# A change to a kernel

A Trainium2 kernel in raw Bass. Each change is traced through the code before it is run; then its result is given, and at the end why.

## The inputs

From the reference program:

~~~python
D_MODEL = 1024
BATCH = 1
SEQ = 256
DEPTH = 2
N_A_LAYERS = DEPTH // 2
N_B_LAYERS = DEPTH - N_A_LAYERS
D_FF = 2816
RWKV_HEAD = 64
RWKV_HEADS = D_MODEL // RWKV_HEAD
LORA_DECAY = 64
LORA_AAA = 64
LORA_GATE = 160
RWKV_LN_EPS = 64e-5
N_SHIFT_MIX = 6
DIFF_HEAD = 64
DIFF_HEADS = D_MODEL // (2 * DIFF_HEAD)
DIFF_V_HEAD = 2 * DIFF_HEAD
Q_BLOCK = 128
NORM_EPS = 1e-6
SUBLN_EPS = 1e-5
DEPTH_2 = 1
CHUNK = 64
HEAD_DIM = 64
RMS_EPS = 1e-6
NEG_INF = -1e30
SWA_Q_HEADS = 8
SWA_KV_HEADS = 2
SWA_GROUP = SWA_Q_HEADS // SWA_KV_HEADS
SWA_WINDOW = 128
SWA_WINDOW_CHUNKS = SWA_WINDOW // CHUNK
SWA_KEYS = (SWA_WINDOW_CHUNKS + 1) * CHUNK
SWA_WIDTH = SWA_Q_HEADS * HEAD_DIM
SWA_KV_WIDTH = SWA_KV_HEADS * HEAD_DIM
SB_HEADS = 8
SB_WIDTH = SB_HEADS * HEAD_DIM
SB_BLOCK = 128
N_BRANCHES = 2
IN_WIDTH = SWA_WIDTH + 2 * SWA_KV_WIDTH + 3 * SB_WIDTH + N_BRANCHES * D_MODEL
PEER_HEADS = 8
PEER_N_KEYS = 128
PEER_N_EXPERTS = PEER_N_KEYS * PEER_N_KEYS
PEER_QUERY_DIM = 256
def setup_inputs(seed=0):
    out = dict(first_inputs(seed))
    for name, value in second_inputs(seed + 1).items():
        if name != "x":
            out[name + "_2"] = value
    return out
def setup_inputs(seed=0):
    import zlib
    import numpy as np
    out = dict(_drawn_inputs(seed))
    spreads = {}
    factors = {'mix_norm': 2.719,
     'rwkv_w1': 4.083,
     'rwkv_w2': 4.118,
     'rwkv_a0': 2.799,
     'rwkv_k_k': 5.094,
     'rwkv_k_a': 4.238,
     'rwkv_ln_g': 4.64,
     'rwkv_ln_b': 3.757,
     'kv_norm': 3.61,
     'k_norm': 4.727,
     'diff_q_norm': 4.956,
     'diff_subln': 5.141,
     'mix_norm_gain_2': 3.862,
     'gate_bias_2': 2.985,
     'swa_q_gain_2': 8.0,
     'swa_k_gain_2': 8.0,
     'swa_sinks_2': 6.143,
     'ffn_norm_gain_2': 15.98}
    for name, (base, spread) in spreads.items():
        noise = np.random.default_rng([zlib.crc32(name.encode()), seed]).standard_normal(out[name].shape)
        drawn = base * np.exp(spread * noise) if base else spread * noise
        out[name] = jnp.asarray(drawn.astype(out[name].dtype))
    for name, factor in factors.items():
        out[name] = (out[name] * factor).astype(out[name].dtype)
    return out
~~~

## The kernel

This version passes the check below. Parts that the changes do not touch are left out, as marked.

~~~python
import math
from contextlib import ExitStack
import numpy as np
import concourse.bass as bass
import concourse.mybir as mybir
from concourse.alu_op_type import AluOpType as ALU
F32 = mybir.dt.float32
F32R = mybir.dt.float32r
U32 = mybir.dt.uint32
ACT = mybir.ActivationFunctionType
AX = mybir.AxisListType
P = 128
T = 256
TB = T // P
D = 1024
KC = D // P
# ... lines 17 to 21 left out
SLOTS = 3
# ... lines 23 to 33 left out
COLS = [("ffn_norm", 4 * KC), ("mix_norm", 2 * KC), ("mu", 6 * KC), ("w0", KC), ("a0", KC), ("k_k", KC),
        ("k_a", KC), ("r_k", KC), ("kv_norm", KC), ("mix_gain_2", KC), ("ffn_gain_2", KC),
        ("subln", 1), ("k_norm", 1), ("q_norm", 1), ("swa_q", 1), ("swa_k", 1)]
CONSTS = [("ident", P), ("iota", P), ("strict", P), ("upto", P), ("pairT", P), ("level", LEVELS * P),
          ("headsel", KC * HEADS), ("headspread", KC * P), ("scan_keep", P), ("causal_dist", 3 * P),
# ... lines 39 to 45 left out
    out, at = {}, 0
# ... lines 47 to 56 left out
def ffn_tile(f, what):
    if what == "down":
        return min(3 * f + 4, FFN_TILES - 1)
    return (0 if f == 0 else 3 * f - 1) + (what == "up")
# ... lines 61 to 63 left out
    def mark(self, *keys, by=1):
        self.count += by
        for key in keys:
            self.values[key] = self.count
        return self.semaphore, by
    def at(self, key):
        return self.semaphore, self.values[key] if key in self.values else self.first_time()
# ... lines 71 to 87 left out
def col(k, name, n=0, size=KC):
    a = COL_AT[name][0] + n * size
    return k.cols[:, a:a + size]
def tile_source(k, n):
# ... lines 92 to 98 left out
    for f in range(FC):
        for what, source in (("gate", 0), ("up", 1)):
# ... lines 101 to 111 left out
def split_high(k, upto):
    scalar = k.scalar
    while k.high_at < min(upto, N_TILES):
        n = k.high_at
        scalar.wait_ge(*k.landed[n % RAW_SLOTS].at(n))
        if n >= SLOTS:
            scalar.wait_ge(*k.tile_used.at(n - SLOTS))
        scalar.activation(k.high[:, n % SLOTS, :], k.raw[:, n % RAW_SLOTS, :], ACT.Copy).then_inc(
            *k.tile_high_made.mark(n))
        k.high_at += 1
def split_low(k, upto):
    vector = k.vector
    while k.low_at < min(upto, N_TILES):
        n = k.low_at
        if not on_pool(n):
            vector.wait_ge(*k.tile_high_made.at(n))
            vector.tensor_tensor(k.low[:, n % SLOTS, :], k.raw[:, n % RAW_SLOTS, :],
                                 k.high[:, n % SLOTS, :].bitcast(F32), ALU.subtract).then_inc(*k.tile_low_made.mark(n))
        k.low_at += 1
def split_low_on_pool(k, upto):
    pool = k.pool
    while k.pool_low_at < min(upto, N_TILES):
        n = k.pool_low_at
        if on_pool(n):
            pool.wait_ge(*k.tile_high_made.at(n))
            pool.tensor_tensor(k.low[:, n % SLOTS, :], k.raw[:, n % RAW_SLOTS, :],
                               k.high[:, n % SLOTS, :].bitcast(F32), ALU.subtract).then_inc(*k.pool_low_made.mark(n))
        k.pool_low_at += 1
def take(k):
    n = k.taken
    k.taken += 1
    k.tensor.wait_ge(*low_made(k, n))
    return n, (k.high[:, n % SLOTS, :], k.low[:, n % SLOTS, :])
def bank(k, name, emptied, key):
    b = k.bank_order[k.bank_turn % len(k.bank_order)]
    k.bank_turn += 1
    if k.bank_emptied[b]:
        before, at = k.bank_emptied[b]
        k.tensor.wait_ge(*before.at(at))
    k.bank_emptied[b] = (emptied, key)
    k.bank_of[name] = b
    return k.psum[:, b, :]
def use_banks(k, banks):
    k.bank_order, k.bank_turn = list(banks), 0
def result(k, name):
    return k.psum[:, k.bank_of.get(name, 0), :]
# ... lines 158 to 161 left out
def part(pair, *index):
    return (pair[0][index], pair[1][index])
EVERY = slice(None)
def block(tb):
    return slice(tb * P, (tb + 1) * P)
def half_of(n):
    return slice(n * BANK, (n + 1) * BANK)
def feature_major(k, ps, src, ready=None):
    n, pair = take(k)
    pair = tuple(t.rearrange("p (k n) -> p k n", k=KC) for t in pair)
    for c in range(KC):
        if ready:
            ready(c)
# ... lines 175 to 180 stand in the diff
        ps = bank(k, (stage, g), k.features_out, (stage, g))
        feature_major(k, ps[:, 0:T], src, ready)
        feature_major(k, ps[:, T:2 * T], src)
        ready = None
def tensor_tokens(k, stage, src, out, ready=None, chunks=KC, first=0, width=BANK, after={}):
    at, end = FIRST[stage]
    rows = TILE // width
    for g in range((end - at) * rows // chunks):
        ps = [bank(k, (stage, tb, g), out, (stage, tb, g)) for tb in range(TB)]
        for c0 in range(0, chunks, rows):
            n, pair = take(k)
            pair = tuple(t.rearrange("p (k n) -> p k n", k=rows) for t in pair)
            for tb in range(TB):
                for c in range(rows):
                    if ready:
                        ready(tb, first + c0 + c)
                    ins = products(k, ps[tb][:, 0:width], part(src, EVERY, first + c0 + c, block(tb)),
                                   part(pair, EVERY, c, EVERY), c0 + c == 0, c0 + c == chunks - 1)
            ins.then_inc(*k.tile_used.mark(n))
        ready = None
        if g in after:
            after[g]()
def turn(k, ps, src, n=4):
    for c in range(n):
        ins = k.tensor.transpose(ps[:, c * P:(c + 1) * P], src[:, c * P:(c + 1) * P], k.ident)
# ... lines 206 to 209 left out
    after = NORMS[s]
    return k.x_loaded[tb].at("x") if after is None else k.x_updated.at((after, tb, 1))
def scalar_norm(k, s, xn, whole, ahead, parts=True):
# ... lines 213 to 217 left out
    split_high(k, ahead)
    scalar.wait_ge(*k.root_made.at((s, 1)))
    scalar.activation(xn[:, 1, :], k.x[:, 1, :], ACT.Copy, scale=k.small[:, 1:2]).then_inc(
        *k.scaled_by_scalar.mark((s, 1)))
    for tb in range(TB if parts else 0):
        for half in range(2):
            scalar.wait_ge(*k.gain_applied.at((s, tb, half)))
            scalar.activation(k.hT[0][:, 4 * half:4 * half + 4, block(tb)], whole[:, 4 * half:4 * half + 4, block(tb)],
                              ACT.Copy).then_inc(*k.h_high_made.mark((s, tb, half)))
def vector_norm(k, s, xn, whole, gain, ahead, parts=True):
    vector = k.vector
    for tb in range(TB):
        ss = k.small[:, tb:tb + 1]
        vector.wait_ge(*k.squares_summed.at((s, tb)))
        vector.tensor_scalar(ss, ss, 1.0 / D, 1e-6, ALU.mult, ALU.add).then_inc(*k.mean_made.mark((s, tb)))
# ... lines 233 to 235 left out
    split_low(k, ahead)
    pieces = [(tb, half) for tb in range(TB) for half in range(2)]
    def low(tb, half):
        chunks = slice(4 * half, 4 * half + 4)
        vector.wait_ge(*k.h_high_made.at((s, tb, half)))
        vector.tensor_tensor(k.hT[1][:, chunks, block(tb)], whole[:, chunks, block(tb)],
                             k.hT[0][:, chunks, block(tb)].bitcast(F32), ALU.subtract).then_inc(
                                 *k.h_low_made.mark((s, tb, half)))
    for i, (tb, half) in enumerate(pieces):
# ... lines 245 to 249 left out
        if i and parts:
            low(*pieces[i - 1])
    if parts:
        low(*pieces[-1])
# ... lines 254 to 259 left out
def tensor_norm(k, s, xn):
    tensor = k.tensor
    for tb in range(TB):
        tensor.wait_ge(*(k.scaled_by_scalar if tb else k.scaled_by_vector).at((s, tb)))
        for half in range(2):
            ps = bank(k, ("norm", s, tb, half), k.gain_applied, (s, tb, half))
            turn(k, ps, xn[:, tb, half_of(half)]).then_inc(*k.x_turned.mark((s, tb, half)))
def h_by_feature(k, s):
    def ready(c):
        if c % 4 == 0:
            k.tensor.wait_ge(*k.h_low_made.at((s, 1, c // 4)))
    return ready
def h_by_token(k, s):
    def ready(tb, c):
        if c % 4 == 0:
            k.tensor.wait_ge(*k.h_low_made.at((s, tb, c // 4)))
    return ready
def vector_add(k, stage, tile):
    vector = k.vector
    for g in range(2):
        split_low(k, tile(g) + SLOTS)
        for tb in range(TB):
            vector.wait_ge(*k.tile_used.at(tile(g)))
            xs = k.x[:, tb, half_of(g)]
            vector.tensor_tensor(xs, result(k, (stage, tb, g)), xs, ALU.add).then_inc(
                *k.x_updated.mark((stage, tb, g), (NAMED_AFTER[stage], tb, g)))
NAMED_AFTER = {"w_o": "rwkv", "diff_w_o": "diff", "w_out": "mix2"}
def tensor_ffn(k, s):
    tensor, r = k.tensor, k.room[s]
    use_banks(k, range(4, 8))
    tensor_norm(k, s, tm(r["norm"][:, 1, :]))
    ready = h_by_feature(k, s)
    def down(f):
        n, pair = take(k)
        for b in range(4 if f == 0 else 0):
            if k.bank_emptied[b]:
                before, key = k.bank_emptied[b]
                tensor.wait_ge(*before.at(key))
        tensor.wait_ge(*k.hidden_low_made.at((s, f)))
        for tb in range(TB):
            still = part((r["hidden_high"], r["hidden_low"]), EVERY, f % 3, block(tb))
            for half in range(2):
# ... lines 302 to 310 stand in the diff
    for tb in range(TB):
        for half in range(2):
            k.bank_emptied[2 * tb + half] = (k.x_updated, (s, tb, half))
    use_banks(k, range(8))
def scalar_ffn(k, s):
    scalar, r, base = k.scalar, k.room[s], FIRST[s][0]
    norm = r["norm"]
# ... lines 318 to 326 stand in the diff
            scalar.wait_ge(*k.tile_used.at(base + ffn_tile(f - 3, "down")))
        scalar.activation(r["hidden_high"][:, f % 3, :], r["act"][:, f % 3, 0, :], ACT.Copy).then_inc(
            *k.hidden_high_made.mark((s, f)))
    split_high(k, base + FFN_TILES - 1 + SLOTS)
def vector_ffn(k, s, gain):
    vector, r, base = k.vector, k.room[s], FIRST[s][0]
    norm = r["norm"]
# ... lines 334 to 342 stand in the diff
        vector.tensor_tensor(r["hidden_low"][:, n, :], r["act"][:, n, 0, :], r["hidden_high"][:, n, :].bitcast(F32),
                             ALU.subtract).then_inc(*k.hidden_low_made.mark((s, f)))
    last = base + FFN_TILES - 1
    split_low(k, last + SLOTS)
    vector.wait_ge(*k.tile_used.at(last))
    for tb in range(TB):
        for half in range(2):
            xs = k.x[:, tb, half_of(half)]
            vector.scalar_tensor_tensor(out=xs, in0=k.psum[:, 2 * tb + half, :], scalar=0.5, in1=xs, op0=ALU.mult,
                                        op1=ALU.add).then_inc(*k.x_updated.mark((s, tb, half)))
def rwkv_rooms(k):
    r = k.room["rwkv"]
    u = lambda i: r["arena"][:, i, :]
    late = r["late"]
    r.update(
        h=fm(u(0)), dx=fm(u(14)), whole=[fm(u(1)), fm(u(6))], xn=tm(u(9)), rT=fm(u(2)), kT=fm(u(3)), aT=fm(u(4)),
        sig=u(5), v_tok=tm(u(6)), g_tok=tm(u(7)), kk=fm(u(8)),
        w_in=u(10)[:, 0:KC * P].rearrange("p (k n) -> p k n", n=P),
        w_g1=u(11)[:, 0:KC * 160].rearrange("p (k n) -> p k n", n=160), w_lo=u(12)[0:64, :], w_g2=u(13),
# ... lines 362 to 364 left out
        rate=u(14), rk=fm(u(13)), inverse_norm=u(10)[0:HEADS, 0:T], sel=u(0)[:, 0:KC * HEADS].rearrange(
# ... lines 366 to 381 left out
    at = (2 * (c // 4) + h) * 4 + c % 4
# ... lines 383 to 385 left out
def sync_rwkv(k, when):
    sync, r, A = k.sync, k.room["rwkv"], k.A
    if when == "first":
        sync.wait_ge(*k.tile_used.at(FIRST["ffn00"][1] - 1))
        for name, dst, src in (
                ("w_in", r["u"](10)[:, 0:KC * P], A["lora_in"]), ("g1", r["u"](11)[:, 0:KC * 160], A["g1"]),
# ... lines 392 to 399 left out
    if when == "select":
        sync.wait_ge(*k.mixed.at((2, 1)))
        a, b = CONST_AT["headsel"]
        sync.dma_start(r["u"](0)[:, 0:KC * HEADS], A["consts"][:, a:b]).then_inc(
# ... lines 404 to 414 left out
def tensor_rwkv(k):
# ... lines 416 to 418 left out
    def low_rank(name, n, weights, width):
        ps = bank(k, name, k.lora_hidden, name)
        tensor.wait_ge(*k.mixed.at((n, 1)))
        for c in range(KC):
            ins = tensor.matmul(ps[0:width, 0:T], weights(c), r["whole"][MIXED[n]][:, c, :], start=(c == 0),
                                stop=(c == KC - 1))
# ... lines 425 to 432 left out
    for name, what, at in (("lora_w", r["hidden_w"], 0), ("lora_a", r["hidden_a"], D)):
        tensor.wait_ge(*k.lora_hidden.at(name))
        for c in range(0, KC, 2):
            ps = bank(k, (name, c), k.lora_out, (name, c))
# ... lines 437 to 442 left out
    for tb in range(TB):
        for g in range(2):
            ps = bank(k, ("g", tb, g), k.g_out, (tb, g))
# ... lines 446 to 453 left out
    for g in range(4):
        ps = bank(k, ("w_r", g), k.features_out, ("w_r", g))
        feature_major(k, ps[:, 0:T], k.hT, mix_ready(0) if g == 0 else None)
        feature_major(k, ps[:, T:2 * T], k.hT)
        if g == 2:
            ps = bank(k, "norms", k.key_norm, "largest")
            tensor.wait_ge(*k.key_squared.at(1))
            tensor.wait_ge(*k.loaded["headsel"].at("headspread"))
            for c in range(KC):
                ins = tensor.matmul(ps[0:HEADS, 0:T], r["sel"][:, c, :], r["square"][:, c * T:(c + 1) * T], start=(c == 0),
                                    stop=(c == KC - 1))
            ins.then_inc(*k.norms_summed.mark("norms"))
    def spread_norms(c):
        ps = bank(k, ("spread", c), k.key_normed, c)
# ... lines 468 to 471 left out
    at = FIRST["w_v"][0]
    for g in range(2):
        ps = [bank(k, ("w_v", tb, g), k.v_out, ("w_v", tb, g)) for tb in range(TB)]
        for c0 in range(0, KC, 2):
            n, pair = take(k)
# ... lines 477 to 480 left out
            for tb in range(TB):
                for c in range(2):
                    ins = products(k, ps[tb], part(other, EVERY, c0 + c, block(tb)), part(pair, EVERY, c, EVERY),
                                   c0 + c == 0, c0 + c == KC - 1)
            ins.then_inc(*k.tile_used.mark(n))
# ... lines 486 to 490 left out
    ps = bank(k, "bonus", k.scaled, "bonus")
    tensor.wait_ge(*k.rk_made.at("rk"))
    tensor.wait_ge(*k.key_norm.at("bonus_sel"))
    for tb in range(TB):
        for c in range(KC):
            ins = tensor.matmul(ps[:, tb * HEADS:(tb + 1) * HEADS], r["rk"][:, c, block(tb)], r["sel"][:, c, :],
                                start=(c == 0), stop=(c == KC - 1))
    ins.then_inc(*k.bonus_done.mark("bonus"))
    tensor.wait_ge(*k.scaled.at("b"))
    for name, src in (("b", r["b_s"]), ("k", r["k_s"])):
        for i, c0 in enumerate((0, 4)):
            ps = bank(k, ("tok", name, i), k.tokens_out, (name, i))
# ... lines 503 to 515 left out
    tensor_tokens(k, "w_o", k.hT, k.x_updated, y_ready)
def tensor_turn_y(k, tb, half):
    r = k.room["rwkv"]
    ps = bank(k, ("turned y", tb, half), k.y_low_made, (tb, half))
# ... lines 520 to 522 left out
def tensor_scan(k, tb):
# ... lines 524 to 526 left out
    for gg in range(2):
        for kind, lhs, rhs in KINDS:
            ps = [bank(k, (kind, tb, 2 * gg + h), k.masked, (kind, tb, 2 * gg + h)) for h in range(2)]
# ... lines 530 to 534 left out
    def per_head(name, half, terms, emptied):
        ps = bank(k, (name, tb, half), emptied, (name, tb, half))
# ... lines 537 to 550 left out
    for n in range(1, LEVELS):
        for g in range(4):
            ps = bank(k, ("X", tb, n, g), k.inverted, ("X", tb, n, g))
# ... lines 554 to 562 left out
        for g in range(4):
            ps = bank(k, ("TIT", tb, n, g), k.inverted, ("TIT", tb, n, g))
# ... lines 565 to 568 left out
            if n < LEVELS - 1:
                ps = bank(k, ("TI", tb, n, g), k.inverted, ("TI", tb, n, g))
# ... lines 571 to 581 left out
    if not tb:
        ps = bank(k, "state", k.state_made, "S0")
# ... lines 584 to 593 left out
def vector_rwkv(k):
# ... lines 595 to 601 left out
    def mix(n, half):
        whole, mu = r["whole"][MIXED[n]], col(k, "mu", n)
        for c in range(4 * half, 4 * half + 4):
            ins = vector.scalar_tensor_tensor(out=whole[:, c, :], in0=dx[:, c, :], scalar=mu[:, c:c + 1], in1=h[:, c, :],
                                              op0=ALU.mult, op1=ALU.add)
        ins.then_inc(*k.mixed.mark((n, half)))
    def mix_low(n, half):
        to = (r["mixed"], k.hT)[n == 0]
# ... lines 610 to 621 left out
    split_low(k, first + SLOTS)
    vector.wait_ge(*k.lora_done.at("lora_g2"))
    mix(0, 0)
    split_low(k, first + 1 + SLOTS)
    mix(0, 1)
    mix_low(0, 0)
    split_low(k, first + 2 + SLOTS)
# ... lines 629 to 632 left out
    split_low(k, first + 3 + SLOTS)
    mid, end = r["mid"], r["end"]
    vector.wait_ge(*k.decays.at("keep"))
    vector.wait_ge(*k.lora_out.at(("lora_w", KC - 2)))
    vector.tensor_tensor_scan(r["sums"], r["keep"], r["sig"], 0.0, ALU.mult, ALU.add).then_inc(*k.decays.mark("sums"))
    split_low(k, first + 5 + SLOTS)
# ... lines 639 to 647 left out
    vector.tensor_tensor(r["carry_scale"], r["carry_scale"], mid_b[:, :, 1], ALU.add).then_inc(*k.decays.mark("carry"))
    vector.tensor_scalar(r["one_less_k_a"], col(k, "k_a"), -1.0, 1.0, ALU.mult, ALU.add).then_inc(*k.decays.mark("k_a"))
    split_low(k, first + 7 + SLOTS)
    first = FIRST["w_r"][0]
    for half in range(2):
        if half == 0:
            vector.wait_ge(*k.tile_used.at(FIRST["w_k"][1] - 1))
        mix(2, half)
        split_low(k, first + half + SLOTS)
        mix_low(2, half)
    split_low(k, first + 5 + SLOTS)
# ... lines 659 to 665 left out
    split_low(k, first + 7 + SLOTS)
# ... lines 667 to 669 left out
    for i, c in enumerate(range(0, KC, 2)):
# ... lines 671 to 695 left out
def vector_scan(k, tb):
# ... lines 697 to 719 left out
    for n in range(1, LEVELS):
# ... lines 721 to 724 left out
        for g in range(4):
            vector.wait_ge(*k.level_products.at(("T", tb, n, g)))
            for name in ("TIT", "TI")[0:1 if n == LEVELS - 1 else 2]:
                vector.tensor_tensor(heads4(r[name], g), result(k, (name, tb, n, g)).rearrange("p (h t) -> p h t", t=P),
                                     heads4(r[name], g), ALU.add).then_inc(*k.inverted.mark((name, tb, n, g)))
# ... lines 730 to 733 left out
    if not tb:
        S0, ps = r["S0"], result(k, "state")
# ... lines 736 to 738 left out
        for h in range(2):
            half = slice(h * HD, (h + 1) * HD)
            vector.tensor_tensor(S0[half, :].rearrange("p (c h i) -> p c h i", h=2, i=HD)[:, :, h, :],
                                 ps[half, :].rearrange("p (c i) -> p c i", i=HD),
                                 r["carry_scale"][half, :].unsqueeze(2).to_broadcast([HD, KC, HD]), ALU.mult).then_inc(
# ... lines 744 to 749 left out
def vector_head_norm(k, tb, half):
# ... lines 751 to 756 left out
    vector.tensor_reduce(mean, heads, AX.X, ALU.add).then_inc(*done.mark())
# ... lines 758 to 764 left out
    vector.tensor_reduce(var.rearrange("p (c h) -> p c h", h=2), squares.rearrange("p c (h i) -> p c h i", i=HD), AX.X,
                         ALU.add).then_inc(*done.mark())
    vector.wait_ge(*done.now())
    vector.tensor_scalar(var, var, 1.0 / HD, 64e-5, ALU.mult, ALU.add).then_inc(*done.mark(("var", tb, half)))
# ... lines 769 to 776 left out
    vector.tensor_tensor(yh, yh, r["y2"][:, cols], ALU.add).then_inc(*k.y_made.mark((tb, half)))
# ... lines 778 to 780 left out
    vector.tensor_tensor(k.hT[1][:, chunks, block(tb)], result(k, ("turned y", tb, half)).rearrange("p (c t) -> p c t", t=P),
                         k.hT[0][:, chunks, block(tb)].bitcast(F32), ALU.subtract).then_inc(*k.y_low_made.mark((tb, half)))
    yield
def scalar_rwkv(k):
# ... lines 785 to 790 left out
    def mix_high(n, half):
# ... lines 792 to 794 left out
        scalar.activation(to[0][:, chunks, :], r["whole"][MIXED[n]][:, chunks, :], ACT.Copy).then_inc(
# ... lines 796 to 809 left out
    for tb in range(TB):
        for g in range(2):
            scalar.wait_ge(*k.lora_used.at(("g", tb, g)))
            scalar.activation(r["g_tok"][:, tb, half_of(g)], result(k, ("g", tb, g)), ACT.Copy).then_inc(
                *k.g_out.mark((tb, g)))
    def evac_k(g):
        split_high(k, first + 2 * g + 1 + SLOTS)
        scalar.wait_ge(*k.tile_used.at(first + 2 * g + 1))
        ps = result(k, ("w_k", g))
# ... lines 819 to 840 left out
    def evac_r(g):
        split_high(k, first_r + 2 * g + 1 + SLOTS)
        scalar.wait_ge(*k.tile_used.at(first_r + 2 * g + 1))
        scalar.activation(r["rT"][:, 2 * g:2 * g + 2, :], result(k, ("w_r", g)).rearrange("p (c t) -> p c t", t=T),
                          ACT.Copy).then_inc(*k.features_out.mark(("w_r", g)))
# ... lines 846 to 856 left out
        ins = scalar.activation(r["rate"][:, c * T:(c + 1) * T], r["aT"][:, c, :], ACT.Identity,
                                scale=col(k, "k_a")[:, c:c + 1], bias=r["one_less_k_a"][:, c:c + 1])
# ... lines 859 to 862 left out
    for g in range(2):
        last = FIRST["w_v"][0] + 4 * g + 3
        split_high(k, last + SLOTS)
        scalar.wait_ge(*k.tile_used.at(last))
        for tb in range(TB):
            scalar.activation(r["v_tok"][:, tb, half_of(g)], result(k, ("w_v", tb, g)), ACT.Copy).then_inc(
                *k.v_out.mark(("w_v", tb, g)))
    split_high(k, FIRST["w_o"][0] + SLOTS)
    for name, dst in (("b", r["b_tok"]), ("k", r["k_tok"])):
        for i in range(2):
            scalar.wait_ge(*k.tokens_turned.at(name + str(i)))
            scalar.activation(dst[:, half_of(i)], result(k, ("tok", name, i)), ACT.Copy).then_inc(
# ... lines 875 to 881 left out
def scalar_head_norm(k, tb, half):
# ... lines 883 to 887 left out
    scalar.activation(k.hT[0][:, 4 * half:4 * half + 4, block(tb)], result(k, ("turned y", tb, half)).rearrange(
        "p (c t) -> p c t", t=P), ACT.Copy).then_inc(*k.y_high_made.mark((tb, half)))
def scalar_scan(k, tb):
    scalar, r = k.scalar, k.room["rwkv"]
    for gg in range(2):
        scalar.wait_ge(*k.scan_products.at(("MT", tb, gg)))
        for g in (2 * gg, 2 * gg + 1):
            scalar.activation(heads4(r["MT"], g), result(k, ("MT", tb, g)).rearrange("p (h t) -> p h t", t=P),
                              ACT.Copy).then_inc(*k.mt_made.mark((tb, g)))
    def per_head(name, dst):
        for half in range(2):
            scalar.wait_ge(*k.per_head_done.at((name, tb, half)))
            scalar.activation(dst[:, half_of(half)], result(k, (name, tb, half)), ACT.Copy).then_inc(
# ... lines 901 to 907 left out
def pool_rwkv(k):
# ... lines 909 to 911 left out
    pool.tensor_tensor(r["before"], r["centred"], r["sig"], ALU.subtract).then_inc(*k.before_made.mark("before"))
# ... lines 913 to 915 left out
    for tb in range(TB):
        for gg in range(2):
            for kind, landed in (("TI", "TI"), ("TIT", "MT")):
                for g in (2 * gg, 2 * gg + 1):
                    pool.wait_ge(*k.masked.at((landed, tb, g)))
                    pool.tensor_tensor(heads4(r[kind], g), heads4(r[kind], g), across(k.ident, 4), ALU.add).then_inc(
# ... lines 922 to 932 left out
def pool_factors(k, tb):
# ... lines 934 to 943 left out
    pool.tensor_tensor(y2, y2, r["ln"][:, D:2 * D], ALU.add).then_inc(*done.mark())
# ... lines 945 to 948 left out
def vector_square_sum(k, buffer, heads, eps, square, ss, done, key, width=HD):
# ... lines 950 to 952 left out
    vector.tensor_reduce(ss, by_head(square, width), AX.X, ALU.add).then_inc(*done.mark())
    vector.wait_ge(*done.now())
    vector.tensor_scalar(ss, ss, 1.0 / width, eps, ALU.mult, ALU.add).then_inc(*done.mark(key))
# ... lines 956 to 965 left out
    r.update(whole=fm(scratch[:, 0, :]), xn=tm(scratch[:, 1, :]), k_tok=tm(scratch[:, 2, :]), square=scratch[:, 0, 0:BANK],
             kT=fm(shared[:, 0, :]), v_tok=tm(shared[:, 1, :]))
# ... lines 968 to 980 left out
def scalar_kv(k):
    scalar, r, first = k.scalar, k.room["kv"], FIRST["w_kv"][0]
    scalar_norm(k, "kv", r["xn"], r["whole"], first + SLOTS)
    for g in range(4):
        last = first + 4 * g + 3
        split_high(k, last + SLOTS)
        scalar.wait_ge(*k.tile_used.at(last))
        for tb in range(TB):
            dst = (r["k_tok"] if g < 2 else r["v_tok"])[:, tb, half_of(g % 2)]
            scalar.activation(dst, result(k, ("w_kv", tb, g)), ACT.Copy).then_inc(*k.kv_out.mark(("w_kv", tb, g)))
# ... lines 991 to 1028 left out
    r.update(whole=fm(u(0)), xn=tm(u(1)), q_tok=tm(u(1)), o_tok=tm(u(1)), square=u(2)[:, 0:BANK], qT=fm(u(4)),
             turned=lambda n: u(9)[:, (n % 4) * BANK:(n % 4) * BANK + BANK], work=lambda n: u(5 + n % 4), lam=u(3)[:, 0:4 * HD],
             pairs=u(3)[:, BANK:BANK + 2 * HD], sums=k.small[:, 16:18], neg_lam=k.small[:, 18:19],
             subln=k.small[:, 19:20], stat=lambda n: k.small[:, 128 + 8 * (n % 4):136 + 8 * (n % 4)])
# ... lines 1033 to 1041 left out
def sync_diff(k):
    sync, r, A = k.sync, k.room["diff"], k.A
    sync.wait_ge(*k.tile_used.at(FIRST["ffn10"][1] - 1))
# ... lines 1045 to 1065 left out
        ps = [bank(k, ("scores", n, m), k.scores_out, (n, m)) for m in range(2)]
# ... lines 1067 to 1074 left out
        ps = bank(k, ("turned", n), k.turned_out, n)
# ... lines 1076 to 1079 left out
        ps = bank(k, ("values", n), k.attended, n)
# ... lines 1081 to 1105 left out
def scalar_diff(k):
    scalar, r, first = k.scalar, k.room["diff"], FIRST["diff_w_q"][0]
    scalar_norm(k, "diff", r["xn"], r["whole"], first + SLOTS)
    for g in range(2):
        last = first + 4 * g + 3
        split_high(k, last + SLOTS)
        scalar.wait_ge(*k.tile_used.at(last))
        for tb in range(TB):
            scalar.activation(r["piece"](tb, g), result(k, ("diff_w_q", tb, g)), ACT.Copy).then_inc(
# ... lines 1115 to 1124 left out
    def turned(n):
        h, qb = DIFF_UNITS[n]
        scalar.wait_ge(*k.weights_turned.at(n))
        scalar.activation(r["turned"](n)[:, 0:(qb + 1) * P], result(k, ("turned", n))[:, 0:(qb + 1) * P], ACT.Copy).then_inc(
            *k.turned_out.mark(n))
    def take_out(n):
        h, qb = DIFF_UNITS[n]
        scalar.wait_ge(*k.values_done.at(n))
        scalar.activation(r["o_tok"][:, qb, h * P:(h + 1) * P], result(k, ("values", n))[:, 0:P], ACT.Copy).then_inc(
            *k.attended.mark(n))
    def out_high(half):
        for tb in range(TB):
            scalar.wait_ge(*k.out_turned.at((tb, half)))
            scalar.activation(k.hT[0][:, 4 * half:4 * half + 4, block(tb)], result(k, ("out", tb, half)).rearrange(
                "p (c t) -> p c t", t=P), ACT.Copy, scale=r["subln"]).then_inc(*k.out_high_made.mark((tb, half)))
# ... lines 1140 to 1152 left out
def vector_diff(k):
# ... lines 1154 to 1160 left out
    vector.tensor_reduce(r["sums"], pairs, AX.X, ALU.add).then_inc(*done.mark("sums"))
# ... lines 1162 to 1189 left out
    def scored(n):
# ... lines 1191 to 1196 left out
        for m in range(2):
            vector.scalar_tensor_tensor(out=s[:, m, :], in0=r["dist"][:, qb * P:qb * P + keys], scalar=slope,
                                        in1=result(k, ("scores", n, m))[:, 0:keys], op0=ALU.mult, op1=ALU.add).then_inc(
# ... lines 1200 to 1202 left out
    def weigh(n):
# ... lines 1204 to 1210 left out
        vector.scalar_tensor_tensor(out=r["work"](n)[:, 2 * T:2 * T + (qb + 1) * P], in0=s[:, 0, :], scalar=st[:, 4:5],
                                    in1=s[:, 1, :], op0=ALU.mult, op1=ALU.add).then_inc(*made.mark(n))
# ... lines 1213 to 1258 left out
    r.update(window=m[:, 0:3 * P], before=m[:, 3 * P:6 * P], before_neg=m[:, 6 * P:9 * P], bias=u(0), sinks=k.small[:, 16:24],
             whole=fm(u(8)), xn=tm(u(9)), q_a=tm(u(1))[:, :, 0:BANK],
             kv_a=u(2)[:, 0:2 * T].rearrange("p (b c) -> p b c", b=TB),
             k_dup=u(2)[:, 2 * T:4 * T].rearrange("p (b g d i) -> p b g d i", b=TB, g=2, d=2),
             qbT=fm(u(3))[:, 0:4, :], kbT=fm(u(3))[:, 4:8, :], v_b=u(4)[:, 0:D].rearrange("p (b c) -> p b c", b=TB),
             gates=[u(5), u(6)], qaT=fm(u(7))[:, 0:4, :], kaT=fm(u(7))[:, 4:6, :], square=u(8)[:, 0:BANK],
# ... lines 1265 to 1275 left out
def sync_mix2(k):
    sync, r, A = k.sync, k.room["mix2"], k.A
    sync.wait_ge(*k.tile_used.at(FIRST["ffn11"][1] - 1))
# ... lines 1279 to 1284 left out
def tensor_mix2(k):
# ... lines 1286 to 1292 left out
        ps = bank(k, ("in_qk_b", g), k.features_out, ("in_qk_b", g))
# ... lines 1294 to 1306 left out
        before, key = k.bank_emptied[b]
# ... lines 1308 to 1317 left out
        ps = [bank(k, ("scores2", n, h), k.scores_out, (2, n, h)) for h in range(2)]
# ... lines 1319 to 1326 left out
        ps = bank(k, ("turned2", n), k.turned_out if stick else k.window_turned_out, (2, n))
# ... lines 1328 to 1332 left out
        ps = bank(k, ("values2", n), k.attended, (2, n))
# ... lines 1334 to 1342 left out
    def gate(i):
# ... lines 1344 to 1352 left out
        ins.then_inc(*k.tile_used.mark(n))
# ... lines 1354 to 1376 left out
    def ready(tb, c):
        if c % 4 == 0:
            tensor.wait_ge(*k.y2_low_made.at((("ya", "yb")[c // 4], tb)))
# ... lines 1380 to 1390 left out
def scalar_mix2(k):
# ... lines 1392 to 1394 left out
    def copied(stage, dst, width=BANK):
        last = FIRST[stage][1] - 1
        split_high(k, last + SLOTS)
        scalar.wait_ge(*k.tile_used.at(last))
        for tb in range(TB):
            scalar.activation(dst[:, tb, :], result(k, (stage, tb, 0))[:, 0:width], ACT.Copy).then_inc(
# ... lines 1401 to 1404 left out
    for g in range(4):
        split_high(k, first + 2 * g + 1 + SLOTS)
        scalar.wait_ge(*k.tile_used.at(first + 2 * g + 1))
        src = result(k, ("in_qk_b", g)).rearrange("p (c t) -> p c t", t=T)
        dst = (r["qbT"] if g < 2 else r["kbT"])[:, 2 * (g % 2):2 * (g % 2) + 2, :]
        scalar.activation(dst, src, ACT.Copy, scale=HD ** -0.5 if g < 2 else 1.0).then_inc(
# ... lines 1411 to 1434 left out
    def turned(n):
        keys = 2 * (MIX2_UNITS[n][1] + 1) * P
        scalar.wait_ge(*k.weights_turned.at((2, n)))
        scalar.activation(r["turned"](n)[:, 0:keys], result(k, ("turned2", n))[:, 0:keys], ACT.Copy).then_inc(
            *k.turned_out.mark((2, n)))
    def take_out(n):
        c, qb, stick = MIX2_UNITS[n]
        scalar.wait_ge(*k.values_done.at((2, n)))
        scalar.activation(r["yb" if stick else "ya"][:, qb, 2 * c * HD:(2 * c + 2) * HD], result(k, ("values2", n))[:, 0:P],
                          ACT.Copy).then_inc(*k.attended.mark((2, n)))
# ... lines 1445 to 1471 left out
    def turned_high(name, tb, first, done, key, made):
        scalar.wait_ge(*done.at(key))
        scalar.activation(k.hT[0][:, first:first + 4, block(tb)], result(k, name).rearrange("p (c t) -> p c t", t=P),
                          ACT.Copy).then_inc(*made.mark(key))
# ... lines 1476 to 1486 left out
def vector_mix2(k):
# ... lines 1488 to 1524 left out
    def scored_window(n):
# ... lines 1526 to 1532 left out
        for h in range(2):
            slope = 2.0 ** (-8.0 * (2 * c + h + 1) / 8)
            vector.scalar_tensor_tensor(out=s[:, h, :], in0=r["window"][:, qb * P:qb * P + keys], scalar=slope,
                                        in1=result(k, ("scores2", n, h))[:, 0:keys], op0=ALU.mult, op1=ALU.add).then_inc(
# ... lines 1537 to 1544 left out
    def weigh_window(n):
        s, st, made = mix2_area(k, n), r["stat"](n), k.window_made
        vector.wait_ge(*k.softened.at((2, n)))
        vector.tensor_tensor(st[:, 4:6], st[:, 4:6], st[:, 2:4], ALU.add).then_inc(*made.mark())
# ... lines 1549 to 1562 left out
    def weigh_stick(n):
# ... lines 1564 to 1573 left out
        vector.tensor_tensor(keep, keep, across(r["before"][:, seen], 2), ALU.mult).then_inc(*done.mark())
# ... lines 1575 to 1578 left out
        vector.tensor_tensor(lb, lb, across(r["before_neg"][:, seen], 2), ALU.add).then_inc(*done.mark())
# ... lines 1580 to 1586 left out
    def biased(g):
        for tb in range(TB):
            vector.wait_ge(*k.tile_used.at(gates + 4 * g + 3))
            vector.tensor_tensor(r["gates"][tb][:, half_of(g)], k.psum[:, tb, :], r["bias"][:, half_of(g)],
                                 ALU.add).then_inc(*k.gates_biased.mark((tb, g)))
# ... lines 1592 to 1612 left out
    def turned_low(name, tb, first, high, made, key):
        chunks = slice(first, first + 4)
        vector.wait_ge(*high.at(key))
        vector.tensor_tensor(k.hT[1][:, chunks, block(tb)], result(k, name).rearrange("p (c t) -> p c t", t=P),
                             k.hT[0][:, chunks, block(tb)].bitcast(F32), ALU.subtract).then_inc(*made.mark(key))
# ... lines 1618 to 1620 left out
    for name, i in (("up_swa", 0), ("up_sb", 1)):
        for g in range(2):
            last = FIRST[name][0] + 2 * g + 1
            split_low(k, last + SLOTS)
            for tb in range(TB):
                to, gate = r["merged"][:, tb, half_of(g)], r["gates"][tb][:, half_of(2 * i + g)]
                vector.wait_ge(*k.tile_used.at(last))
                vector.wait_ge(*k.gates_made.at((tb, 2 * i + g)))
                if i:
                    vector.tensor_tensor(r["part"][2 * g + tb], result(k, (name, tb, g)), gate, ALU.mult).then_inc(
                        *k.merged_made.mark((name, tb, g)))
                    vector.wait_ge(*k.merged_made.now())
                    vector.tensor_tensor(to, to, r["part"][2 * g + tb], ALU.add).then_inc(*k.merged_made.mark(("whole", tb, g)))
                else:
                    vector.tensor_tensor(to, result(k, (name, tb, g)), gate, ALU.mult).then_inc(
# ... lines 1636 to 1659 left out
    r.update(unit=unit, whole=fm(unit(0)), xn=tm(unit(1)), keys=unit(7).rearrange("p (s k) -> p s k", k=KEYS),
             qT=active[:, 8 * 8:8 * 10, :], score=[unit(12 + tb).rearrange("p (s k) -> p s k", k=KEYS) for tb in range(TB)],
             negated=k.small[:, 128:128 + LOTS], lots=picked[:, :, :].rearrange("p w (q n) -> p w q n", n=LOT))
# ... lines 1663 to 1682 left out
def sync_peer(k):
    sync, r, A = k.sync, k.room["peer"], k.A
    sync.wait_ge(*k.tile_used.at(FIRST["w_out"][1] - 1))
# ... lines 1686 to 1691 left out
def tensor_peer(k):
# ... lines 1693 to 1695 left out
    ready = h_by_feature(k, "peer")
    base = FIRST["peer_q"][0]
    def scores(h):
        ps = bank(k, ("expert_scores", h), k.expert_scores_out, h)
# ... lines 1700 to 1707 left out
    def turn_picks(tb):
        ps = bank(k, ("picks", tb), k.picked_made, tb)
        w = r["pick"][tb]
        tensor.wait_ge(*k.picks_made.at(("gate", tb)))
# ... lines 1712 to 1715 left out
        ps = bank(k, ("lot", side, q), k.weighed, (side, q))
# ... lines 1717 to 1737 left out
        ps = bank(k, ("peer_q", g), k.features_out, ("peer_q", g))
# ... lines 1739 to 1743 left out
        ps = bank(k, ("peer_u", g), k.activated, g)
# ... lines 1745 to 1755 left out
    for pair in range(HALF):
# ... lines 1757 to 1760 left out
        for i in range(2):
# ... lines 1762 to 1769 left out
            ins.then_inc(*k.tile_used.mark(n))
# ... lines 1771 to 1774 left out
def scalar_peer(k):
# ... lines 1776 to 1784 left out
    def gate(tb):
        w = r["pick"][tb]
        scalar.wait_ge(*k.picks_made.at(("shifted", tb)))
        scalar.activation(w["gate"], w["gate"], ACT.Exp).then_inc(*k.gate_exp.mark(tb))
# ... lines 1789 to 1816 left out
    def out(g):
        if g < PH:
            scalar.wait_ge(*k.tile_used.at(base + 2 * g + 1))
            scalar.activation(r["qT"][:, 2 * g:2 * g + 2, :], result(k, ("peer_q", g)).rearrange("p (c t) -> p c t", t=T),
                              ACT.Copy).then_inc(*k.features_out.mark(("peer_q", g)))
        else:
# ... lines 1823 to 1827 left out
            scalar.wait_ge(*k.tile_used.at(u + 2 * g + 1))
            scalar.activation(r["active"][:, 2 * g:2 * g + 2, :], result(k, ("peer_u", g)).rearrange(
                "p (j t) -> p j t", j=2), ACT.Gelu).then_inc(*k.activated.mark(g))
    def part_high(pair):
        if pair >= 3:
            scalar.wait_ge(*k.tile_used.at(v + 2 * (pair - 3) + 1))
        chunks = slice(2 * (pair % 3), 2 * (pair % 3) + 2)
        scalar.wait_ge(*k.weighed.at((2 * pair // HALF, LOTS - 1)))
        scalar.activation(k.hT[0][:, chunks, :], r["active"][:, 2 * pair:2 * pair + 2, :], ACT.Copy).then_inc(
            *k.part_high_made.mark(pair))
    for step in range(16 + KEYS):
        if step and step % 2 == 0:
            out(step // 2 - 1)
        split_high(k, base + step + SLOTS)
# ... lines 1842 to 1848 left out
    for pair in range(HALF):
# ... lines 1850 to 1855 left out
        for i in range(2):
            split_high(k, v + 2 * pair + i + SLOTS)
# ... lines 1858 to 1860 left out
def vector_peer(k):
# ... lines 1862 to 1888 left out
    def pick(tb, step):
        w, done = r["pick"][tb], k.picks_made
        spare = w["spare"]
        if step < 8:
            first, step = step // 4 * 4, step % 4
            if step == 0:
# ... lines 1895 to 1897 left out
                for n in range(4):
                    ins = vector.tensor_tensor(spare[:, 2 * n * T:(2 * n + 1) * T].rearrange("p (a b) -> p a b", b=TOP),
                                               spread(w["top"][:, first + n, 0, :], TOP), across(w["top"][:, first + n, 1, :], TOP),
                                               ALU.add)
# ... lines 1902 to 1905 left out
        elif step < 16:
# ... lines 1907 to 1921 left out
            else:
# ... lines 1923 to 1926 left out
                vector.tensor_reduce(w["chosen"][side][:, mine], flat, AX.X, ALU.add).then_inc(*done.mark())
        elif step == 16:
            vector.tensor_tensor(w["gate"], w["best"], w["best"][:, :, 0:1].to_broadcast([P, PH, TOP]),
                                 ALU.subtract).then_inc(*done.mark(("shifted", tb)))
        elif step == 17:
            vector.wait_ge(*k.gate_exp.at(tb))
            vector.tensor_reduce(w["total"], w["gate"], AX.X, ALU.add).then_inc(*done.mark())
# ... lines 1934 to 1936 left out
            vector.tensor_tensor(w["gate"], w["gate"], spread(w["total"], TOP), ALU.mult).then_inc(
                *done.mark(("gate", tb)))
# ... lines 1939 to 1983 left out
    def part_low(pair):
        chunks = slice(2 * (pair % 3), 2 * (pair % 3) + 2)
        vector.wait_ge(*k.part_high_made.at(pair))
        vector.tensor_tensor(k.hT[1][:, chunks, :], r["active"][:, 2 * pair:2 * pair + 2, :],
                             k.hT[0][:, chunks, :].bitcast(F32), ALU.subtract).then_inc(*k.part_low_made.mark(pair))
    step = 0
    for step in range(16 + KEYS):
        split_low(k, base + step + SLOTS)
# ... lines 1992 to 1997 left out
    for pair in range(HALF):
# ... lines 1999 to 2004 left out
        for i in range(2):
            split_low(k, v + 2 * pair + i + SLOTS)
# ... lines 2007 to 2009 left out
    vector.wait_ge(*k.tile_used.at(N_TILES - 1))
    for tb in range(TB):
        for half in range(2):
            xs = k.x[:, tb, half_of(half)]
            vector.tensor_tensor(xs, k.psum[:, 2 * tb + half, :], xs, ALU.add).then_inc(*k.x_updated.mark(("peer", tb, half)))
# ... lines 2015 to 2118 left out
def rooms(k, nc):
# ... lines 2120 to 2129 left out
    k.room["rwkv"]["mixed"] = tuple(early.enter_context(nc.sbuf_tensor(f"rwkv_mixed_{n}", [P, KC, T], F32R))
                                    for n in ("high", "low"))
# ... lines 2132 to 2137 left out
    room("ffn10", **ffn).close()
    room("diff", arena=([P, 10, UNIT], F32), dist=([P, 3 * P], F32)).close()
    shared.close()
    room("ffn11", **ffn).close()
    room("mix2", arena=([P, 15, UNIT], F32), masks=([P, 9 * P], F32)).close()
    room("peer", picked=([P, 3, T], F32), iota=([P, P], F32), active=([P, KEYS, T], F32),
         onehot=([P, 2, LOT * (KEYS + HALF)], F32)).close()
    rwkv_rooms(k), kv_rooms(k), diff_rooms(k), mix2_rooms(k), peer_rooms(k)
def program(nc, A, out, stack, tables):
    k = Core()
    k.A = A
    k.tensor, k.vector, k.scalar, k.pool, k.sync = nc.tensor, nc.vector, nc.scalar, nc.gpsimd, nc.sync
    sb = lambda name, shape, dtype=F32: stack.enter_context(nc.sbuf_tensor(name, shape, dtype))
# ... lines 2151 to 2157 stand in the diff
    k.cols = sb("cols", [P, N_COLS])
    k.ident = sb("ident", [P, P])[:, :]
    k.small = sb("small", [P, 256])
    k.minus_half = sb("minus_half", [P, 16])[:, :]
    k.psum = stack.enter_context(nc.psum_tensor("psum", [P, 8, BANK], F32))
    k.landed = [signal(f"landed_{i}") for i in range(RAW_SLOTS)]
    k.x_loaded = [signal(f"x_loaded_{tb}") for tb in range(TB)]
    k.loaded = {name: signal(f"loaded_{name}") for name in LOADS}
    k.tile_high_made = signal("tile_high_made")
    k.tile_low_made = signal("tile_low_made")
    k.pool_low_made = signal("pool_low_made")
    k.tile_used = signal("tile_used")
    k.squares_summed = signal("squares_summed")
    k.mean_made = signal("mean_made")
    k.root_made = signal("root_made")
    k.scaled_by_vector = signal("scaled_by_vector")
    k.scaled_by_scalar = signal("scaled_by_scalar")
    k.x_turned = signal("x_turned")
    k.gain_applied = signal("gain_applied")
    k.h_high_made = signal("h_high_made")
# ... lines 2178 to 2183 stand in the diff
    k.features_out = signal("features_out")
    k.tokens_copied = signal("tokens_copied")
    k.kv_out = signal("kv_out")
    k.q_out = signal("q_out")
    k.v_out = signal("v_out")
    k.g_out = signal("g_out")
    k.lora_hidden = signal("lora_hidden")
    k.lora_done = signal("lora_done")
    k.lora_out = signal("lora_out")
    k.lora_used = signal("lora_used")
    k.mixed = signal("mixed")
    k.mix_high_made = signal("mix_high_made")
    k.mix_low_made = signal("mix_low_made")
    k.dx_made = signal("dx_made")
# ... lines 2198 to 2301 left out
def feature_tiles(w):
    k, n = w.shape
    return w.reshape(KC, P, n // P, P).transpose(2, 1, 0, 3).reshape(n // P, P, TILE)
# ... lines 2305 to 2308 left out
def constants():
# ... lines 2310 to 2319 left out
    sel = np.zeros((P, KC, HEADS))
    for c in range(KC):
# ... lines 2322 to 2324 left out
    parts["headspread"] = np.zeros((P, KC * P))
# ... lines 2326 to 2336 left out
def kernel(**inputs):
# ... lines 2338 to 2348 left out
    arrays["ffn_in"] = a["ffn_w_in"].reshape(2, 2, KC, P, 2, FC, P).transpose(0, 1, 5, 4, 3, 2, 6).reshape(
        2, 2, FC, 2, P, TILE)
    arrays["ffn_out"] = a["ffn_w_out"].reshape(2, 2, FC, P, D)
    rows = lambda w: w.reshape(KC, P, -1).transpose(1, 0, 2)
    arrays["lora_in"] = np.concatenate([rows(a["rwkv_w1"][0]), rows(a["rwkv_a1"][0])], axis=2).reshape(P, KC * P)
    arrays["g1"] = rows(a["rwkv_g1"][0]).reshape(P, KC * 160)
# ... lines 2355 to 2376 left out
    u = a["peer_u_2"][0].reshape(KEYS, KEYS, KC, P)
# ... lines 2378 to 2390 left out
    result = run_bass_kernel_spmd(nc, [launch], core_ids=[0])
    return result.results[0]["out_dram"].reshape(1, T, D)
~~~

## The check

Each version is built for the chip and then run in the instruction-level simulator with its race detector on. The run must end, and the outputs must be finite and agree with the reference within bounds. A version can fail by a data race, a semaphore race, a deadlock, NaN or inf, wrong values, a read of memory that it has not written, or a refusal by the build. The simulator fills memory that was never written with NaN and refuses most reads of bytes that still belong to an earlier tile. The race detector takes semaphore waits and drains, with what follows from them, as order. Queue order serves between TensorE's matmuls and transposes, except in the row-tile case below; on another engine it does not order a compute instruction's write after an earlier compute instruction's read, whatever the distance. It also counts as data races, when nothing orders them, two engines on one PSUM bank and 32-partition quadrant, reads included; two matmuls from different row tiles of one tiling mode into one bank and quadrant; and two Pool instructions in which different Q7 cores both read or both write the same 16 partitions, the cores being counted from each operand's start partition. A wait on an engine's compute instruction covers its earlier compute instructions. Most reads of SBUF or PSUM bytes last written under another tensor's name are refused, padding included.

## Change 1, to the kernel above

~~~diff
--- before.py
+++ after.py
@@ -175,6 +175,19 @@
         ins = products(k, ps, part(pair, EVERY, c, EVERY), part(src, EVERY, c, EVERY), c == 0, c == KC - 1)
     ins.then_inc(*k.tile_used.mark(n))
     return n
+def feature_major_side_by_side(k, ps, both, ready=None):
+    n, (high, low) = take(k)
+    high, low = (t.rearrange("p (k n) -> p k n", k=KC) for t in (high, low))
+    for c in range(KC):
+        if ready:
+            ready(c)
+        if c:
+            k.tensor.matmul(ps[:, 0:T], low[:, c, :], both[:, c, 0, :], start=False, stop=False, skip_group_check=True)
+        ins = k.tensor.matmul(ps, high[:, c, :], both[:, c, :, :], start=(c == 0), stop=(c == KC - 1),
+                              skip_group_check=True)
+        if c == 0:
+            k.tensor.matmul(ps[:, 0:T], low[:, c, :], both[:, c, 0, :], start=False, stop=False, skip_group_check=True)
+    ins.then_inc(*k.tile_used.mark(n))
 def tensor_features(k, stage, src, ready=None):
     first, end = FIRST[stage]
     for g in range((end - first) // 2):
@@ -302,9 +315,8 @@
                 ins = products(k, k.psum[:, 2 * tb + half, :], still, part(pair, EVERY, half_of(half)), f == 0, f == FC - 1)
         ins.then_inc(*k.tile_used.mark(n))
     for f in range(FC):
-        ps = bank(k, (s, f), k.hidden_made, (s, f))
-        feature_major(k, ps[:, 0:T], k.hT, ready if f == 0 else None)
-        feature_major(k, ps[:, T:2 * T], k.hT)
+        feature_major_side_by_side(k, bank(k, (s, f, "gate"), k.gate_summed, (s, f)), k.h_both, ready if f == 0 else None)
+        feature_major_side_by_side(k, bank(k, (s, f, "up"), k.up_summed, (s, f)), k.h_both)
         if f:
             down(f - 1)
     down(FC - 1)
@@ -318,9 +330,19 @@
     scalar_norm(k, s, tm(norm[:, 1, :]), fm(norm[:, 0, :]), base + SLOTS)
     for f in range(FC):
         up = base + ffn_tile(f, "up")
+        gate_tile = up - 1 - (f > 0)
+        split_high(k, gate_tile + SLOTS)
+        if f >= 3:
+            scalar.wait_ge(*k.hidden_low_made.at((s, f - 3)))
+        scalar.wait_ge(*k.tile_used.at(gate_tile))
+        scalar.activation(r["act"][:, f % 3, 1, :], result(k, (s, f, "gate"))[:, T:2 * T], ACT.Copy).then_inc(
+            *k.low_sum_out.mark((s, f, "gate")))
         split_high(k, up + SLOTS)
         scalar.wait_ge(*k.tile_used.at(up))
-        scalar.activation(r["act"][:, f % 3, 1, :], result(k, (s, f))[:, 0:T], ACT.Silu).then_inc(*k.silu_made.mark((s, f)))
+        scalar.activation(r["act"][:, f % 3, 0, :], result(k, (s, f, "up"))[:, T:2 * T], ACT.Copy).then_inc(
+            *k.low_sum_out.mark((s, f, "up")))
+        scalar.wait_ge(*k.gate_summed.at((s, f)))
+        scalar.activation(r["act"][:, f % 3, 1, :], r["act"][:, f % 3, 1, :], ACT.Silu).then_inc(*k.silu_made.mark((s, f)))
         split_high(k, up + SLOTS + 1)
         scalar.wait_ge(*k.hidden_made.at((s, f)))
         if f >= 3:
@@ -334,9 +356,18 @@
     vector_norm(k, s, tm(norm[:, 1, :]), fm(norm[:, 0, :]), gain, base + SLOTS)
     for f in range(FC):
         up, n = base + ffn_tile(f, "up"), f % 3
+        gate, up_sum = result(k, (s, f, "gate")), result(k, (s, f, "up"))
+        split_low(k, up + SLOTS - 1)
+        vector.wait_ge(*k.low_sum_out.at((s, f, "gate")))
+        vector.tensor_tensor(r["act"][:, n, 1, :], gate[:, 0:T], r["act"][:, n, 1, :], ALU.add).then_inc(
+            *k.gate_summed.mark((s, f)))
         split_low(k, up + SLOTS)
+        vector.wait_ge(*k.low_sum_out.at((s, f, "up")))
+        vector.tensor_tensor(r["act"][:, n, 0, :], up_sum[:, 0:T], r["act"][:, n, 0, :], ALU.add).then_inc(
+            *k.up_summed.mark((s, f)))
+        vector.wait_ge(*k.up_summed.at((s, f)))
         vector.wait_ge(*k.silu_made.at((s, f)))
-        vector.tensor_tensor(r["act"][:, n, 0, :], r["act"][:, n, 1, :], result(k, (s, f))[:, T:2 * T], ALU.mult).then_inc(
+        vector.tensor_tensor(r["act"][:, n, 0, :], r["act"][:, n, 1, :], r["act"][:, n, 0, :], ALU.mult).then_inc(
             *k.hidden_made.mark((s, f)))
         split_low(k, up + SLOTS + 1)
         vector.wait_ge(*k.hidden_high_made.at((s, f)))
@@ -2151,7 +2182,8 @@
     def signal(name):
         return Signal(stack.enter_context(nc.semaphore(name)), tables.setdefault(name, {}))
     k.x = sb("x", [P, TB, D])
-    k.hT = (sb("hT_high", [P, KC, T], F32R), sb("hT_low", [P, KC, T], F32R))
+    k.h_both = sb("hT", [P, KC, 2, T], F32R)
+    k.hT = (k.h_both[:, :, 0, :], k.h_both[:, :, 1, :])
     k.raw = sb("raw_tiles", [P, RAW_SLOTS, TILE])
     k.high = sb("tile_high", [P, SLOTS, TILE], F32R)
     k.low = sb("tile_low", [P, SLOTS, TILE], F32R)
@@ -2178,6 +2210,9 @@
     k.h_low_made = signal("h_low_made")
     k.x_updated = signal("x_updated")
     k.silu_made = signal("silu_made")
+    k.gate_summed = signal("gate_summed")
+    k.low_sum_out = signal("low_sum_out")
+    k.up_summed = signal("up_summed")
     k.hidden_made = signal("hidden_made")
     k.hidden_high_made = signal("hidden_high_made")
     k.hidden_low_made = signal("hidden_low_made")
~~~

### Trace

1. The hunks, in order.
 - New `feature_major_side_by_side`: one tile taken, a whole bank `ps` (512 columns), moving operand `both[:, c, :, :]`, marks `tile_used`.
 - `tensor_ffn`: two banks per f, `(s, f, "gate")` and `(s, f, "up")`, emptied by `gate_summed` and `up_summed`.
 - `scalar_ffn`: new `gate_tile`, two Copy evacuations of columns T:2T into `act`, mark `low_sum_out`, and Silu in place.
 - `vector_ffn`: two adds from PSUM columns 0:T into `act`, then the product from SBUF.
 - `program`: `hT` becomes one tensor `[P, KC, 2, T]` with two views.
 - Three new semaphores.

2. New matmul function. At c=0, `high x both` runs with `start=True` over 512 columns, exactly one 2 KiB bank, then `low x h_high` adds into columns 0:T. For c=1..7 the low product comes first and the high one second; the last, at c=7, has `stop=True`. Could a late start erase the low product? Only c=0 has start and it is issued first. The Trainium skill's PSUM page says a `first_mm` clears the bits of the whole bank, and nothing earlier in this group exists to lose. The three products add up to gate = columns 0:T plus columns T:2T. Arithmetic closes.

3. Operand legality. `both[:, c, :, :]` is 2 x 256 contiguous F32R elements, 512 moving columns, which the TensorE page allows for every dtype. The output is fp32 in PSUM. Size of `hT`: 8*2*256*4 = 16384 bytes per partition, equal to the two old tensors of 8192 bytes. The views `k.hT[0]` and `k.hT[1]` are written by `scalar_norm` and `vector_norm` under the one new name.

4. Is `h` complete when read? `ready(0)` waits `h_low_made` at `(s, 1, 0)`, and the pieces run (0,0), (0,1), (1,0), (1,1), so it covers both token blocks of chunks 0 to 3. `ready(4)` waits (1,1). Each low piece waits its `h_high_made`. Both halves of `both` are therefore ready, and the up call follows on the same engine.

5. Banks. `use_banks(k, range(4, 8))`, and `tensor_norm` takes 4, 5, 6, 7. Then f=0: gate 4, up 5. f=1: gate 6, up 7. f=2: gate 4, waiting `gate_summed` at `(s, 0)`. That mark comes from the vector add, which waits `low_sum_out` for gate, so the scalar read of the other half is done as well. Up banks close in the same way through `up_summed`.

6. Do ScalarE and VectorE meet on one bank? The vector add on a gate bank waits the scalar's `low_sum_out` for that f; the up add likewise. Those two engines are ordered.

7. Now the wait that puts the tensor writes before the scalar read: `gate_tile = up - 1 - (f > 0)`. The tile order from `ffn_tile` is `(0 if f == 0 else 3 * f - 1) + (what == "up")`. f=0: gate 0, up 1. f=1: gate 2, up 3. Down of 0 is 3*0+4 = 4. f=2: gate 5, up 6, then down of 1 = 7. The tensor loop takes tiles in that very order: gate, up, then `down(f - 1)` for f >= 1. Hence the gate tile is always `up - 1`.
 - f=0: gate_tile = 1-1-0 = 0, correct.
 - f=1: gate_tile = 3-1-1 = 1, which is the up tile of f=0; the gate tile is 2.
 - f=2: 6-1-1 = 4, the down tile of 0; the gate tile is 5.
 - f=21, taking FC as 2816/128 = 22: up 63, gate_tile 61, the down tile of 19; the gate tile is 62.
 So for every f >= 1 the scalar waits one tile too early.

8. Does another wait cover it? Question for f=1: what has ScalarE seen of `tile_used` before its Copy from bank 6?
 - In f=0, `split_high(k, up + SLOTS + 1)` goes to n < base+5, so n = base+4 waits `tile_used` at base+1.
 - The `hidden_made` wait at f=0 follows `silu_made` and `up_summed`, which rest on tiles 0 and 1.
 - In f=1, `split_high(k, gate_tile + SLOTS)` goes to n < base+4, already passed, and the explicit wait is base+1 again.
 - `hidden_low_made` at f-3 is only waited from f=3, and concerns f=0 then.
 - VectorE's waits in f=0 reach at most `tile_high_made` for base+4, that is tile base+1 again.
 Nothing includes the end of tile base+2. ScalarE's Copy of `psum[:, 6, T:2T]` and TensorE's sixteen matmuls into bank 6 are unordered. Reads and writes on one bank and its quadrants by two engines count as a race, and the PSUM page describes such a pair as a collision.

9. A middle trip, f=3: up 9, gate tile 8, wait on 7. The earlier `split_high` at f=2 goes to n = base+9, waiting `tile_used` base+6. `hidden_low_made` at f=0 says nothing of tile 8. The bank is 6 (gates alternate 4, 6), still unordered. The vector add of columns 0:T waits only on `low_sum_out` and `gate_summed` chains, so it inherits the missing order and can read partial sums.

10. The up path: `scalar.wait_ge(*k.tile_used.at(up))` names the right tile, so its Copy follows the last matmul. The up copy therefore comes too late to protect the gate copy, which is issued before it.

11. `act` slots. At f=3 slot 0 is rewritten after `hidden_low_made` at f=0, whose producer is the last reader of slot 0, itself waiting on `hidden_high_made`. Silu in place waits `gate_summed`; the product waits `silu_made` and `up_summed`. These close.

12. Deadlock check. For f=1 `split_low(k, up + SLOTS - 1)` asks n <= base+4, made high by ScalarE in f=0. Tile 2 of the tensor needs only halves already made. No cycle appears. Each new semaphore has a single incrementing engine.

13. Weighing. The risky places are the two reads of the gate bank from f=1 on, first in the earliest feed-forward stage. No schedule supplies an ordering edge, so the detector is expected to report TensorE's write of bank 6 against ScalarE's Copy. Wrong values could follow from the same fault, but the race is met at the access itself. The build side shows nothing refused in the printed lines.

Verdict before the run: it fails with a data race (chance of passing: 4 in 100).

### Result

The version failed with a data race.

~~~text
PsumBankConflict: PSUM bank conflict (core 0): Activation READ(psum) and the earlier PE WRITE(psum) both use PSUM bank 6, partitions 0-31, and nothing orders them: the earlier instruction is PE instruction #64 and engine Activation is only synchronized with PE instructions through #48.
Prior Instruction I-1452 :  PE Matmult out=[dt.float32@psum_set+3072:[[4096, 128], [1, 512]]] in=[dt.float32r@hT_set+3584:[[4096, 128], [1, 512]], dt.float32r@tile_high_set+2944:[[3072, 128], [1, 128]]] start_tensor_calc=False stop_tensor_calc=True tile_size=(128, 128) tile_position=(0, 0)  update:S[tile_used]++1
Current Instruction I-16205 : ACT Activation wait:S[tile_used]>=2 out=[dt.float32@ffn00_act_set+768:[[1536, 128], [1, 256]]] in=[dt.float32@psum_set+3328:[[4096, 128], [1, 256]], 0, 1, 0] func=ActivationFunctionType.Copy  update:S[low_sum_out]++1
~~~

## Trying a fix

Step 7 found it: at f=1 `gate_tile` is 1, hence ACT's `tile_used` >= 2. That covers PE through #48, while #64, the third tile's c=7 matmul, still writes bank 6. The repair names tile `up - 1`; no other printed wait repeats the slip.

~~~diff
--- before.py
+++ after.py
@@ -331,5 +331,5 @@
     for f in range(FC):
         up = base + ffn_tile(f, "up")
-        gate_tile = up - 1 - (f > 0)
+        gate_tile = up - 1
         split_high(k, gate_tile + SLOTS)
         if f >= 3:
~~~

The gate Copy now waits for the last gate matmul, and VectorE's add inherits that order through `low_sum_out`. `split_high` runs one tile further, to n = up + 1, needing only tile up - 2. From f=2 that is down of f-2, whose hidden part was finished two trips earlier, so no cycle appears. The space total is unchanged. The remaining risk is a fault hidden behind this first one: reuse of `act` early in a stage, or left-out users of the new `hT` views. Chance of passing: 88 in 100.

The patched version passed the check.

The pass confirms that tile `up - 1` is the right one for the gate Copy to wait for, on every f, and that no second fault lay behind it. It does not show what a chip does, since the patched version was not run on one. The patch cures the fault: it adds the order that the Copy needs. It gives up no part of the change; the overlap that it ends was the race itself.

## Why change 1 failed

The rule that decides the case is the check's: two engines on one PSUM bank and 32-partition quadrant need an order, reads included. Before the change both halves lay in one bank, and the first reader, the Silu, waited for `tile_used` at `up`, the later of the two tiles.

By the Trainium skill's PSUM page a chip would be harmed: an overlap raises `PSUM_COLLISION` and colliding reads return wrong data, and an early read takes unfinished sums. Not run.

The trace in hindsight. Step 7 decided it, by setting `gate_tile` beside the tile order, and step 8 showed that no other wait covers the gate tile. Step 9 errs in "waits only on `low_sum_out` and `gate_summed` chains": the vector add waits `low_sum_out` and marks `gate_summed`, which it never waits on. Its conclusion, that the add inherits the missing order, stands. The failing run settles f=1; it did not reach the trips f=3 and f=21, so their races were not seen in a run. The patched version keeps the layout, banks and new semaphores, which settles for the checker the doubts closed in steps 2, 3, 11 and 12.

To carry over. When a wait names a tile by an index formula, compute that formula for the first trips against the order in which the producing engine takes the tiles, and check that the awaited tile is the last one written into the PSUM bank before the read, or one that the producing engine takes after it.
